# A change to a kernel

A Trainium2 kernel in Tile. Each change is traced through the code before it is run; then its result is given, and at the end why.

## The inputs

From the reference program:

~~~python
D_MODEL = 1024
BATCH = 1
SEQ = 1024
DEPTH = 2
CTX_LEN = 256
GRID_W = 64
HEAD_DIM = 64
ROPE_BASE = 10000.0
EPS = 1e-6
NEG_INF = -1e30
ATTN_SCALE = HEAD_DIM ** -0.5
Q_BLOCK = 128
N_EVEN = (DEPTH + 1) // 2
N_ODD = DEPTH // 2
A_HEADS = 8
A_KV_HEADS = 2
A_GROUP = A_HEADS // A_KV_HEADS
WINDOW = 128
A_WIDTH = A_HEADS * HEAD_DIM
B_HEADS = 4
B_VDIM = 2 * HEAD_DIM
B_WIDTH = B_HEADS * B_VDIM
EVEN_SPLITS = (A_WIDTH, A_KV_HEADS * HEAD_DIM, A_KV_HEADS * HEAD_DIM, A_WIDTH,
               B_HEADS * 2 * HEAD_DIM, B_HEADS * 2 * HEAD_DIM, B_WIDTH, B_WIDTH)
EVEN_IN = sum(EVEN_SPLITS)
G_HEADS = 4
G_DK = (D_MODEL // 2) // G_HEADS
G_DV = D_MODEL // G_HEADS
G_RANK = 16
G_TAU = 16.0
G_CHUNK = 64
ODD_SPLITS = (G_HEADS * G_DK, G_HEADS * G_DK, G_HEADS * G_DV, G_HEADS * G_DV, G_RANK, G_RANK)
ODD_IN = sum(ODD_SPLITS)
kernel_name = 'hybrid_window_diff_gla_prefix_dit'
_drawn_inputs = setup_inputs
def setup_inputs(seed: int = 0) -> dict:
    key = jax.random.key(seed)
    ks = jax.random.split(key, 32)
    f32 = jnp.float32
    def nrm(k, shape, scale):
        return jax.random.normal(k, shape, f32) * scale
    def gain(k, shape):
        return 1.0 + 0.1 * jax.random.normal(k, shape, f32)
    D = D_MODEL
    return {
        'x': nrm(ks[0], (BATCH, SEQ, D), 1.0),
        'c': nrm(ks[1], (BATCH, D), 1.0),
        'ctx': nrm(ks[2], (BATCH, CTX_LEN, D), 1.0),
        'c_ctx': nrm(ks[3], (D,), 1.0),
        'adaln_w': nrm(ks[4], (DEPTH, D, 3 * D), 0.5 * D ** -0.5),
        'adaln_b': nrm(ks[5], (DEPTH, 3 * D), 0.02),
        'norm_g': gain(ks[6], (DEPTH, D)),
        'w_out': nrm(ks[7], (DEPTH, D, D), D ** -0.5),
        'ab_w_in': nrm(ks[8], (N_EVEN, D, EVEN_IN), D ** -0.5),
        'a_q_norm': gain(ks[9], (N_EVEN, HEAD_DIM)),
        'a_k_norm': gain(ks[10], (N_EVEN, HEAD_DIM)),
        'a_sink': nrm(ks[11], (N_EVEN, A_HEADS), 0.5),
        'b_q_norm': gain(ks[12], (N_EVEN, HEAD_DIM)),
        'b_k_norm': gain(ks[13], (N_EVEN, HEAD_DIM)),
        'b_lambda_q1': nrm(ks[14], (N_EVEN, HEAD_DIM), 0.1),
        'b_lambda_k1': nrm(ks[15], (N_EVEN, HEAD_DIM), 0.1),
        'b_lambda_q2': nrm(ks[16], (N_EVEN, HEAD_DIM), 0.1),
        'b_lambda_k2': nrm(ks[17], (N_EVEN, HEAD_DIM), 0.1),
        'b_subln': gain(ks[18], (N_EVEN, B_VDIM)),
        'gla_w_in': nrm(ks[19], (N_ODD, D, ODD_IN), D ** -0.5),
        'gla_wa_f': nrm(ks[20], (N_ODD, G_RANK, G_HEADS * G_DK), G_RANK ** -0.5),
        'gla_ba_f': nrm(ks[21], (N_ODD, G_HEADS * G_DK), 0.1),
        'gla_wa_b': nrm(ks[22], (N_ODD, G_RANK, G_HEADS * G_DK), G_RANK ** -0.5),
        'gla_ba_b': nrm(ks[23], (N_ODD, G_HEADS * G_DK), 0.1),
        'gla_out_norm': gain(ks[24], (N_ODD, G_DV)),
    }
def setup_inputs(seed=0):
    import zlib
    import numpy as np
    out = dict(_drawn_inputs(seed))
    spreads = {}
    factors = {'a_q_norm': 8.0,
     'a_k_norm': 8.0,
     'a_sink': 8.0,
     'b_q_norm': 8.0,
     'b_k_norm': 8.0,
     'b_lambda_q1': 64.0,
     'b_lambda_k1': 8.0,
     'b_lambda_q2': 8.0,
     'b_lambda_k2': 5.396,
     'b_subln': 4.632,
     'gla_ba_f': 8.0,
     'gla_wa_b': 2.781,
     'gla_ba_b': 8.0,
     'gla_out_norm': 2.992}
    for name, (base, spread) in spreads.items():
        noise = np.random.default_rng([zlib.crc32(name.encode()), seed]).standard_normal(out[name].shape)
        drawn = base * np.exp(spread * noise) if base else spread * noise
        out[name] = jnp.asarray(drawn.astype(out[name].dtype))
    for name, factor in factors.items():
        out[name] = (out[name] * factor).astype(out[name].dtype)
    return out
~~~

## The kernel

This version passes the check below. Parts that the changes do not touch are left out, as marked.

~~~python
import math
from contextlib import ExitStack
import numpy as np
import concourse.bass as bass
import concourse.tile as tile
from concourse import mybir
from concourse.masks import make_identity
F32 = mybir.dt.float32
F32R = mybir.dt.float32r
BF16 = mybir.dt.bfloat16
I32 = mybir.dt.int32
AF = mybir.ActivationFunctionType
ALU = mybir.AluOpType
AX = mybir.AxisListType
PSUM = bass.MemoryType.PSUM
P = 128
D = 1024
KB = 8
NT = 10
NX = 8
# ... lines 21 to 24 left out
def f(ap):
    return ap.bitcast(F32)
def drain(g):
    for _ in g:
        pass
# ... lines 30 to 35 left out
def merge(fg, scale, bg):
    owed = 0.0
    for w in fg:
        owed += w * scale
        while owed > 0 and bg is not None:
            c = next(bg, None)
            if c is None:
                bg = None
            else:
                owed -= c
    if bg is not None:
        drain(bg)
class K:
    def __init__(self, tc, es, a):
        self.tc, self.nc, self.es, self.a = tc, tc.nc, es, a
# ... lines 51 to 54 left out
    def pool(self, name, bufs=1, **k):
        return self.es.enter_context(self.tc.tile_pool(name=name, bufs=bufs, **k))
    def st(self, pool, shape, tag, dt=F32, bufs=None):
        k = {} if bufs is None else {"bufs": bufs}
        return pool.tile(shape, dt, tag=tag, name=self.nm(tag), **k)
# ... lines 60 to 62 left out
        self.ps = self.pool("ps", space=PSUM)
# ... lines 64 to 73 left out
    def condition(self, c):
# ... lines 75 to 78 left out
        nc.scalar.activation(th, self.ccol, AF.Tanh, scale=0.5)
        sl = self.st(c, [P, KB, 2], "csl")
        nc.vector.scalar_tensor_tensor(sl, th, 1.0, self.ccol, op0=ALU.add, op1=ALU.mult)
        self.s32 = self.st(c, [P, KB, 16, 2], "s32")
        nc.vector.tensor_scalar(self.s32, sl.unsqueeze(2).to_broadcast([P, KB, 16, 2]), 0.5, None, op0=ALU.mult)
# ... lines 84 to 88 left out
            for j in range(4):
                nc.gpsimd.affine_select(out=self.sel[:, s, :], in_=self.sel[:, s, :], compare_op=ALU.not_equal,
                                        fill=1.0, base=-(32 * j + s), pattern=[[0, P]], channel_multiplier=1)
    def rsqrt(self, out, x):
        self.nc.gpsimd.tensor_tensor(out, x, self.mhalf[: x.shape[0], : x.shape[1]], op=ALU.pow)
# ... lines 94 to 115 stand in the diff
    def adaln_later(self, stage, pool):
# ... lines 117 to 123 stand in the diff
    def adaln_cols(self, layer, rows, n):
        nc, c = self.nc, self.cp
        sh = self.st(c, [P, 2, KB], f"sh{layer}")
        ga = self.st(c, [P, 2, KB], f"ga{layer}")
        for q in range(n // P):
            tp = self.st(self.ps, [P, 4, P], "T", bufs=2)
            nc.tensor.transpose(tp[:, 0, :], rows[:, q * P:(q + 1) * P], self.ident)
            tv = tp[:, 0, :].rearrange("p (j r) -> p j r", r=32)
            for j in range(4):
# ... lines 133 to 135 left out
                elif b < 2 * KB:
                    nc.vector.tensor_scalar(ga[:, :, b - KB], tv[:, j, 0:2], 1.0, self.ng[:, layer, b - KB:b - KB + 1],
                                            op0=ALU.add, op1=ALU.mult)
        return sh, ga
    def adaln_gate(self, rows, c0, n, s, pool, tag):
        nc = self.nc
        g = self.st(pool, [P, D], tag)
        for x in range(0, D, 256):
            col = 2048 + x
            j, o = (col - c0) // n, (col - c0) % n
            pb = self.st(self.ps, [P, 512], "T", bufs=2)
            nc.tensor.matmul(pb[:, 0:256], lhsT=self.sel[32 * j:32 * j + 32, s, :],
                             rhs=rows[32 * j:32 * j + 32, o:o + 256], start=True, stop=True,
                             tile_position=(32 * j, 0))
            nc.scalar.copy(g[:, x:x + 256], pb[:, 0:256])
        return g
    def norm_tile(self, pool, x, xn):
        nc = self.nc
        ss = self.st(pool, [P, 1], "nss", bufs=4)
        nc.scalar.activation(xn, x, AF.Square, accum_out=ss)
# ... lines 156 to 159 left out
        nc.vector.tensor_scalar(xn, x, r, None, op0=ALU.mult)
    def transpose_tile(self, xT, t, xn):
        nc = self.nc
        for h in range(2):
            tp = self.st(self.ps, [P, 4, P], "T", bufs=2)
            for q in range(4):
                k = 4 * h + q
                nc.tensor.transpose(tp[:, q, :], xn[:, k * P:(k + 1) * P], self.ident)
            nc.scalar.copy(xT[:, 4 * h:4 * h + 4, t * P:(t + 1) * P], tp)
    def split_h(self, pool, hp, xT, s, sh, ga):
        nc = self.nc
        for k in range(KB):
            h32 = self.st(pool, [P, 256], "h32", bufs=2)
            nc.vector.tensor_scalar(h32, xT[:, k, :], ga[:, s, k:k + 1], sh[:, s, k:k + 1], op0=ALU.mult, op1=ALU.add)
            nc.scalar.copy(hp[:, 0, k, :], h32)
            nc.vector.tensor_tensor(hp[:, 1, k, :], h32, f(hp[:, 0, k, :]), op=ALU.subtract)
    def mm3(self, ps, lhs, rhs, chunk=0, cost=0):
        nc = self.nc
        n = len(lhs)
        c = 0
        for k in range(n):
            (lh, ll), (rh, rl) = lhs[k], rhs[k]
            for m, (x, y) in enumerate(((lh, rh), (lh, rl), (ll, rh))):
                nc.tensor.matmul(ps, lhsT=x, rhs=y, start=(k == 0 and m == 0), stop=(k == n - 1 and m == 2))
                c += 1
                if chunk and c % chunk == 0:
                    yield chunk * cost
    def mm3a(self, ps, lhs, rhs):
        for _ in self.mm3(ps, lhs, rhs):
            pass
    def split(self, hi, lo, src):
        self.nc.scalar.copy(hi, src)
        self.nc.vector.tensor_tensor(lo, src, f(hi), op=ALU.subtract)
    def layer0(self):
        nc, a, tc = self.nc, self.a, self.tc
        self.hT_d = [tc.dram_tile([P, 2, KB, 256], F32, name=f"hT_d{i}") for i in range(NPAIR)]
# ... lines 196 to 201 stand in the diff
            self.lp = es.enter_context(tc.tile_pool(name="l0b", bufs=1))
            es2 = es.enter_context(ExitStack())
            self.pp = es2.enter_context(tc.tile_pool(name="l0p", bufs=1))
            with ExitStack() as es1:
# ... lines 206 to 213 stand in the diff
                sh, ga = self.adaln_cols(0, rows, 512)
                self.rope_tables(0)
                st = self.l0_state(0)
                get = (self.l0_x, lambda p: self.l0_h(p, sh, ga))
                self.st_w = None
                merge(self.l0_proj(0, st, get), 0.3, self.adaln_later(stage, ap))
            self.ap = es.enter_context(tc.tile_pool(name="l0c", bufs=1, reuse_waits="tile"))
            self.l0_consts()
            for u in range(1, 7):
                if u < 6:
                    st2 = self.l0_state(u)
                    fill = self.l0_proj(u, st2, (None, self.l0_load_h))
                    fc = 55000
                else:
                    st2 = None
                    fill = self.l0_gates()
                    fc = 26000
                att = self.l0_attn_a(u - 1, st) if u < 3 else self.l0_attn_b(u - 3, st)
                merge(att, fc / 10, fill)
                st = st2
        with ExitStack() as es:
            self.op = es.enter_context(tc.tile_pool(name="l0o", bufs=1, reuse_waits="tile"))
            self.l0_out()
    def l0_gains(self):
        nc, a = self.nc, self.a
        gn = self.gain = self.st(self.pp, [P, 8, 64], "gn")
        nc.sync.dma_start(gn, a["gains"].to_broadcast([P, 8 * 64]).rearrange("p (a d) -> p a d", a=8))
        for q in (0, 2):
            nc.vector.tensor_scalar(gn[:, 2 * q:2 * q + 2, :], gn[:, 2 * q:2 * q + 2, :], 0.125, None, op0=ALU.mult)
# ... lines 243 to 290 left out
    def l0_load_h(self, p):
        hp = self.h_tile()
        self.nc.sync.dma_start(f(hp), self.hT_d[p][:])
        return hp
    def l0_x(self, p):
        nc, a, ap = self.nc, self.a, self.ap
        self.xn[p] = []
        for i in (2 * p, 2 * p + 1):
# ... lines 299 to 301 left out
            xn = self.st(ap, [P, D], "xn", bufs=2)
            self.norm_tile(ap, x, xn)
            self.xn[p].append(xn)
    def l0_h(self, p, sh, ga):
        xT = self.st(self.ap, [P, KB, 256], "xT", bufs=1)
        for t in range(2):
            self.transpose_tile(xT, t, self.xn[p][t])
        hp = self.h_tile()
# ... lines 310 to 318 left out
    def l0_proj(self, u, st, get_h):
# ... lines 320 to 324 left out
        nxt = get_h(4)
        rhs = [(x[:, 0, 0:UC], x[:, 1, 0:UC]) for x in w]
        wg = [(x[:, 0, UC:512], x[:, 1, UC:512]) for x in w]
        pend = None
        order = (4, 0, 1, 2, 3)
        for x, p in enumerate(order):
            hp = nxt
            if x < 4:
                if pre:
                    pre(order[x + 1])
                else:
                    nxt = get_h(order[x + 1])
            yield from self.l0_gate(u, p, hp, wg)
            for t in range(2):
# ... lines 339 to 342 left out
                if t == 0 and x < 4 and pre:
                    nxt = get_h(order[x + 1])
                if pend is not None:
                    yield from pend
                pend = self.l0_qkv(famA, i, ps, st)
                next(pend)
        yield from pend
    def l0_gate(self, b, p, hp, wg):
        nc, pp = self.nc, self.pp
        ps = self.st(self.ps, [P, 512], "proj", bufs=2)
# ... lines 353 to 355 left out
        gg = self.st(pp, [P, 5, 64], "qs", bufs=4).rearrange("p a d -> p (a d)")[:, 0:256]
        nc.vector.scalar_tensor_tensor(gg, th, 1.0, ps[:, 0:256], op0=ALU.add, op1=ALU.mult)
        nc.sync.dma_start(self.g_d[:][b * P:(b + 1) * P, p * 256:(p + 1) * 256], gg)
    def l0_gates(self):
        w = [self.load_w(self.a["w_gate"], k, 256) for k in range(KB)]
        for p in range(NPAIR):
            hp = self.l0_load_h(p)
# ... lines 363 to 365 left out
    def l0_qkv(self, famA, i, ps, st):
        nc, pp, lp = self.nc, self.pp, self.lp
# ... lines 368 to 373 left out
        sq = qs()
# ... lines 375 to 382 left out
        xn = qs()
# ... lines 384 to 430 left out
    def l0_attn_a(self, g, st):
        nc, lp, ap = self.nc, self.lp, self.ap
        kk, qs, vs = st["k"], st["q"], st["v"]
        pend = None
        for i in (8, 9, 0, 1, 2, 3, 4, 5, 6, 7):
# ... lines 436 to 440 left out
            for hp in range(2):
                S = self.st(self.ps, [P, 1536], "S")
                pos = []
                for hh in range(2):
                    base = hh * n
                    order = band + [8, 9] if (hh == 1 and nb == 3) else [8, 9] + band
# ... lines 447 to 477 left out
                es = self.st(ap, [P, 2], "aes", bufs=4)
# ... lines 479 to 492 left out
                pend = self.l0_attn_a2(g, i, hp, blocks, pos, hi, lo, wts, vs)
        yield from pend
    def l0_attn_a2(self, g, i, hp, blocks, pos, hi, lo, wts, vs):
        nc, lp, ap = self.nc, self.lp, self.ap
# ... lines 497 to 511 left out
        O = self.st(self.ps, [P, 512], "O")
# ... lines 513 to 524 left out
    def l0_attn_b(self, h, st):
        nc, lp, ap = self.nc, self.lp, self.ap
        kk, qs, vs = st["k"], st["q"], st["v"]
        pend = None
        post = []
        for p in (4, 0, 1, 2, 3):
# ... lines 531 to 533 left out
            pair = dict(p=p, h=h, kc0=kc0, n=n, nb=nb, wts=[], z1=[], vs=vs)
            for t in range(2):
# ... lines 536 to 538 left out
                for s in range(2):
                    S = self.st(self.ps, [P, 1536], "S")
                    rows = slice(64 * s, 64 * s + 64)
# ... lines 542 to 570 left out
                pend = self.l0_attn_b2(pair, t, hi, lo, post)
        yield from pend
        for x in post:
            yield from x
    def l0_attn_b2(self, pair, t, hi, lo, post):
        nc, lp, ap = self.nc, self.lp, self.ap
        nb, wts, vs = pair["nb"], pair["wts"], pair["vs"]
        for j in range(nb // 2):
            if t == 0:
                wts.append(self.st(ap, [P, 2, 2, 256], "wt", F32R, bufs=5))
            tp = self.st(self.ps, [P, 4, P], "T", F32R, bufs=2)
            for b in range(2):
                for x, src in enumerate((hi, lo)):
                    nc.tensor.transpose(tp[:, 2 * b + x, :], src[:, (2 * j + b) * P:(2 * j + b + 1) * P], self.identr)
            (nc.vector.tensor_copy if j % 3 == 2 else nc.scalar.copy)(
                wts[j][:, :, :, t * P:(t + 1) * P], f(tp).rearrange("p (b x) q -> p b x q", b=2))
            yield 0.08
        if t == 0:
            return
        O = self.st(self.ps, [P, 512], "O")
        Ov = O[:, 0:256]
        for b in range(nb):
            v = vs[pair["kc0"] // P + b]
# ... lines 594 to 597 left out
            if b % 2:
                yield 0.03
        sc = self.st(ap, [P, 512], "sc", bufs=2)
        o32, sq = sc[:, 0:256], sc[:, 256:512]
# ... lines 602 to 612 stand in the diff
        for t in range(2):
            nc.vector.scalar_tensor_tensor(rs[:, t:t + 1], sp[:, t:t + 1], 1.0 / 128, pair["z1"][t], op0=ALU.mult,
# ... lines 615 to 624 stand in the diff
                             stop=True)
        y = dg[:, 256:512]
        nc.vector.scalar_tensor_tensor(y, o32, self.subln, bp[:, 0:256], op0=ALU.mult, op1=ALU.mult)
        nc.sync.dma_start(self.oT_d[:][512 + h * P:512 + (h + 1) * P, p * 256:(p + 1) * 256], y)
        yield 0
    def load_wout(self, layer, pool):
        out = []
        for k in range(KB):
            raw = self.st(pool, [P, D], "woraw", bufs=2)
            self.nc.sync.dma_start(raw, self.a["w_out"][layer, k * P:(k + 1) * P, :])
            w = self.st(pool, [P, 2, D], "wo", F32R, bufs=KB)
            self.split(w[:, 0, :], w[:, 1, :], raw)
            out.append(w)
        return out
    def out_tile(self, wo, hl, gt, res, dst):
        nc = self.nc
        for h in range(2):
            ps = self.st(self.ps, [P, 512], "proj", bufs=2)
            sl = slice(512 * h, 512 * h + 512)
            self.mm3a(ps, [(hl[:, 0, k, :], hl[:, 1, k, :]) for k in range(KB)], [(x[:, 0, sl], x[:, 1, sl]) for x in wo])
            nc.vector.tensor_tensor(dst[:, sl], ps, gt[:, sl], op=ALU.mult)
            nc.vector.tensor_tensor(dst[:, sl], dst[:, sl], res[:, sl], op=ALU.add)
    def l0_out(self):
        nc, a = self.nc, self.a
        op = self.op
        wo = self.load_wout(0, op)
        self.h1_d = [self.tc.dram_tile([P, 2, KB, 256], F32, name=f"h1_d{i}") for i in range(NPAIR)]
        rows0 = self.st(op, [P, 256], "ar")
# ... lines 653 to 659 stand in the diff
                i = 2 * p + t
                cols = slice(i * P, (i + 1) * P)
                o = self.st(op, [P, KB, P], "oo", bufs=2)
                nc.sync.dma_start(o, self.oT_d[:][:, cols].rearrange("(b p) q -> p b q", p=P))
                g = self.st(op, [P, KB, P], "og", bufs=2)
                nc.sync.dma_start(g, self.g_d[:][:, cols].rearrange("(b p) q -> p b q", p=P))
                x = self.st(op, [P, D], "xin", bufs=2)
                src = a["x"][i * P:(i + 1) * P, :] if i < NX else a["ctx"][(i - NX) * P:(i - NX + 1) * P, :]
                nc.sync.dma_start(x, src)
                nc.vector.scalar_tensor_tensor(o, o, 0.5, g, op0=ALU.mult, op1=ALU.mult)
                hl = self.st(op, [P, 2, KB, P], "ohl", F32R, bufs=2)
                self.split(hl[:, 0], hl[:, 1], o)
                x1 = self.st(op, [P, D], "x1", bufs=2)
                self.out_tile(wo, hl, gts[0 if i < NX else 1], x, x1)
                if i < NX:
# ... lines 675 to 783 stand in the diff
        nc.sync.dma_start(self.onb, self.a["onorm"].to_broadcast([P, 256]))
        self.tri = []
        one = self.st(lp, [P, P], "kmt", bufs=3)
        nc.gpsimd.memset(one, 1.0)
        for s in (1, -1):
            m = self.st(lp, [P, P], f"tri{s}", I32)
            nc.gpsimd.affine_select(out=m, in_=one, compare_op=ALU.is_ge, fill=0.0, base=0, pattern=[[s, P]],
                                    channel_multiplier=-s)
            self.tri.append(m)
        self.abuf = []
        for i in range(2):
            t = self.st(lp, [P, 2, P], f"abuf{i}")
            nc.gpsimd.memset(t, 0.0)
            self.abuf.append(t)
    def load_w1(self, src, k, ncols):
        nc, lp = self.nc, self.lp
        raw = self.st(lp, [P, ncols], "wraw", bufs=2)
        nc.sync.dma_start(raw, src[:, k, :])
        w = self.st(lp, [P, 2, ncols], "w", F32R, bufs=9)
# ... lines 803 to 823 stand in the diff
                    nc.scalar.copy(kT[:, cols], ps[:, 0:256])
            for t in range(2):
                i = 2 * p + t
# ... lines 827 to 848 stand in the diff
            nc.vector.tensor_tensor(q, qT, e[:, 0:NX * P], op=ALU.mult)
            e2 = self.st(lp, [P, NT * P], "E", bufs=1)
            nc.scalar.activation(e2, Dt, AF.Exp, scale=-1.0 / 16)
            k = self.st(lp, [P, NT * P], f"km{d}")
# ... lines 853 to 858 stand in the diff
        for x in range(NT - 1):
            for d in range(2):
                n = orders[d][x]
                nx = orders[d][x + 1]
                tp = self.st(self.ps, [P, 512], "T", bufs=2)
                nc.tensor.transpose(tp[:, 0:P], km[d][:, n * P:(n + 1) * P], self.ident)
                kt = self.st(lp, [P, P], "kmt", bufs=3)
                nc.scalar.copy(kt, tp[:, 0:P])
                ds = self.st(self.ps, [P, 1536], "S")
                nc.tensor.matmul(ds[:, 0:256], lhsT=kt, rhs=vs[n], start=True, stop=True)
                u = self.st(lp, [P, 256], f"U{d}", bufs=2)
# ... lines 870 to 882 stand in the diff
            av = aps[:, 0:256].rearrange("p (d t) -> p d t", d=2)
            for d in range(2):
                nc.tensor.matmul(av[:, d, :], lhsT=km[d][:, bl], rhs=qm[d][:, bl], start=True, stop=True)
            ab = self.abuf[n % 2]
            for d in range(2):
                nc.vector.copy_predicated(ab[:, d, :], self.tri[d], av[:, d, :])
            at = self.st(lp, [P, P], "at", bufs=2)
            nc.vector.tensor_tensor(at, ab[:, 0, :], ab[:, 1, :], op=ALU.add)
            O = self.st(self.ps, [P, 512], "O")
            Ov = O[:, 0:256]
            nc.tensor.matmul(Ov, lhsT=qm[0][:, bl], rhs=T[0][n], start=True, stop=False)
            nc.tensor.matmul(Ov, lhsT=qm[1][:, bl], rhs=T[1][n], start=False, stop=False)
            nc.tensor.matmul(Ov, lhsT=at, rhs=vs[n], start=False, stop=True)
            sq = self.st(lp, [P, 256], "osq", bufs=1)
            ss = self.st(lp, [P, 1], "oss", bufs=4)
            nc.scalar.activation(sq, Ov, AF.Square, accum_out=ss)
            ms = self.st(lp, [P, 1], "oms", bufs=4)
            nc.vector.tensor_scalar(ms, ss, 1.0 / 256, EPS, op0=ALU.mult, op1=ALU.add)
            r = self.st(lp, [P, 1], "orr", bufs=4)
            self.rsqrt(r, ms)
            y = self.st(lp, [P, 256], "oy", bufs=2)
# ... lines 904 to 909 stand in the diff
        rows1 = self.st(op, [P, 768], "ar1")
        nc.sync.dma_start(rows1, self.r1_d[:])
        self.make_sel(op)
        gt = self.adaln_gate(rows1, 0, 768, 0, op, "gt")
        for i in range(NX):
            y = self.st(op, [P, D], "yin", bufs=2)
            nc.sync.dma_start(y, self.y_d[:][i * P:(i + 1) * P, :])
            x = self.st(op, [P, D], "xin", bufs=2)
            nc.sync.dma_start(x, self.x1_d[:][i * P:(i + 1) * P, :])
            hl = self.st(op, [P, 2, KB, P], "ohl", F32R, bufs=2)
            for hh in range(2):
                tp = self.st(self.ps, [P, 4, P], "T", bufs=2)
# ... lines 922 to 925 left out
                nc.scalar.copy(hl[:, 0, sl, :], tp)
                nc.vector.tensor_tensor(hl[:, 1, sl, :], tp, f(hl[:, 0, sl, :]), op=ALU.subtract)
            o = self.st(op, [P, D], "fo", bufs=2)
            self.out_tile(wo, hl, gt, x, o)
            nc.sync.dma_start(a["out"][i * P:(i + 1) * P, :], o)
def _head_perm():
    r = np.arange(16)
    return np.concatenate([r, 32 + r, 16 + r, 48 + r])
def layout(inputs):
    g = {k: np.asarray(v) for k, v in inputs.items()}
    hp = _head_perm()
# ... lines 937 to 950 left out
    def ph(m):
        n = m.shape[1] // 64
        return m.reshape(D, n, 64)[:, :, hp].reshape(D, n * 64)
    gates = np.concatenate([ga, gb], 1)
    units = []
    for u in range(2):
        units.append(kt(np.concatenate([ph(qa[:, 256 * u:256 * u + 256]), ph(ka[:, 64 * u:64 * u + 64]),
                                        va[:, 64 * u:64 * u + 64], gates[:, P * u:P * u + P]], 1)))
    for h in range(4):
        s = slice(128 * h, 128 * h + 128)
        units.append(kt(np.concatenate([ph(qb[:, s]), ph(kb[:, s]), vb[:, s], gates[:, P * (h + 2):P * (h + 3)]], 1)))
    o["w_unit"] = np.ascontiguousarray(np.stack(units))
    o["w_gate"] = np.ascontiguousarray(kt(gates[:, 6 * P:]))
    sw = np.concatenate([np.arange(32, 64), np.arange(32)])
    gl = []
    for nme in ("a_q_norm", "a_k_norm", "b_q_norm", "b_k_norm"):
        v = g[nme][0][hp]
        gl += [v, v[sw]]
    o["gains"] = np.ascontiguousarray(np.stack(gl).reshape(1, 512))
    o["lam"] = np.ascontiguousarray(np.concatenate(
        [g["b_lambda_q1"][0], g["b_lambda_k1"][0], g["b_lambda_q2"][0], g["b_lambda_k2"][0]]).reshape(1, 256))
    o["sink"] = np.ascontiguousarray(g["a_sink"].reshape(1, 8))
    o["subln"] = np.ascontiguousarray(g["b_subln"].reshape(128, 1))
    w = g["gla_w_in"][0]
    wq, wk, wv, wg, wr = w[:, :512], w[:, 512:1024], w[:, 1024:2048], w[:, 2048:3072], w[:, 3072:]
    o["w_head"] = np.ascontiguousarray(np.stack([kt(np.concatenate(
        [wq[:, 128 * h:128 * h + 128], wk[:, 128 * h:128 * h + 128], wv[:, 256 * h:256 * h + 256],
         wg[:, 256 * h:256 * h + 256]], 1)) for h in range(4)]))
# ... lines 979 to 986 stand in the diff
    ar = (pos // 64).astype(np.float32)[:, None] * inv[None]
    ac = (pos % 64).astype(np.float32)[:, None] * inv[None]
    cos = np.concatenate([np.cos(ar), np.cos(ac)] * 2, 1)
    sin = np.concatenate([-np.sin(ar), -np.sin(ac), np.sin(ar), np.sin(ac)], 1)
    o["rope"] = np.ascontiguousarray(
        np.stack([cos, sin]).astype(np.float32).reshape(2, NX, P, 64).transpose(2, 0, 1, 3))
    return o
def build(nc, aps):
    with tile.TileContext(nc, schedule_with_timeline_sim=True) as tc:
# ... lines 996 to 1003 stand in the diff
    import concourse.bacc as _bacc
    from concourse.bass_utils import run_bass_kernel_spmd as _run
    nc = _bacc.Bacc("TRN2", target_bir_lowering=False, num_devices=1)
    ins = layout(inputs)
# ... lines 1008 to 1010 left out
    aps["out"] = nc.dram_tensor("out", (D, D), F32, kind="ExternalOutput").ap()
    build(nc, aps)
    r = _run(nc, [arrays], core_ids=[0])
    return r.results[0]["out"].reshape(1, D, D)
~~~

## The check

Each version is built for the chip and then run in the instruction-level simulator with its race detector on. The run must end, and the outputs must be finite and agree with the reference within bounds. A version can fail by a data race, a semaphore race, a deadlock, NaN or inf, wrong values, a read of memory that it has not written, or a refusal by the build. The simulator fills memory that was never written with NaN and refuses most reads of bytes that still belong to an earlier tile. Tile gives a tile its slot at its first write; tiles of one tag take their slots in the order in which the code first writes them, while other ready work may be reordered; a deadlock over slots is found when the kernel is built.

## Change 1, to the kernel above

~~~diff
--- before.py
+++ after.py
@@ -94,22 +94,24 @@
     def adaln_rows(self, layer, c0, n, stage, per, psum, out_pool, tag):
         nc, a = self.nc, self.a
         ps = psum()
-        br = stage(n)
+        br = self.st(out_pool, [P, n], "arb")
         for j in range(4):
             nc.sync.dma_start(br[32 * j:32 * j + 32, :],
                               a["adaln_b"][layer:layer + 1, c0 + n * j:c0 + n * (j + 1)].to_broadcast([32, n]))
         for k in range(KB):
+            yield 860 * n / 512
+            w = {}
             for j0 in range(0, 4, per):
-                yield 215 * per * n / 512
-                w = stage(per * n)
-                nc.sync.dma_start(w, a["adaln_w"][layer, k * P:(k + 1) * P, c0 + n * j0:c0 + n * (j0 + per)])
-                for j in range(j0, j0 + per):
-                    for x in range(0, n, 512):
-                        e = min(n, x + 512)
-                        nc.tensor.matmul(ps[32 * j:32 * j + 32, x:e],
-                                         lhsT=self.s32[:, k, :, :].rearrange("p a b -> p (a b)"),
-                                         rhs=w[:, n * (j - j0) + x:n * (j - j0) + e], start=(k == 0),
-                                         stop=(k == KB - 1), tile_position=(0, 32 * j))
+                t = stage(per * n)
+                nc.sync.dma_start(t, a["adaln_w"][layer, k * P:(k + 1) * P, c0 + n * j0:c0 + n * (j0 + per)])
+                for j in range(per):
+                    w[j0 + j] = t[:, n * j:n * j + n]
+            for x in range(0, n, 512):
+                e = min(n, x + 512)
+                for j in range(4):
+                    nc.tensor.matmul(ps[32 * j:32 * j + 32, x:e],
+                                     lhsT=self.s32[:, k, :, :].rearrange("p a b -> p (a b)"), rhs=w[j][:, x:e],
+                                     start=(k == 0), stop=(k == KB - 1), tile_position=(0, 32 * j))
         rows = self.st(out_pool, [P, n], tag)
         nc.vector.tensor_tensor(rows, ps[:, 0:n], br, op=ALU.add)
         return rows
@@ -117,7 +119,7 @@
         psum = lambda: self.st(self.ps, [P, 1536], "S")
         rows = yield from self.adaln_rows(0, 2048, 256, stage, 4, psum, pool, "ar")
         self.nc.sync.dma_start(self.r0_d[:], rows)
-        rows = yield from self.adaln_rows(1, 0, 768, stage, 2, psum, pool, "ar1")
+        rows = yield from self.adaln_rows(1, 0, 768, stage, 1, psum, pool, "ar1")
         self.nc.sync.dma_start(self.r1_d[:], rows)
         self.sh1, self.ga1 = self.adaln_cols(1, rows, 768)
         yield 1300
@@ -196,6 +198,11 @@
         self.oT_d = tc.dram_tile([D, NT * P], F32, name="oT_d")
         self.g_d = tc.dram_tile([D, NT * P], F32, name="g_d")
         self.x1_d = tc.dram_tile([D, D], F32, name="x1_d")
+        self.D_d = tc.dram_tile([P, 8, NT * P], F32, name="D_d")
+        self.y_d = tc.dram_tile([D, D], F32, name="y_d")
+        self.tot = self.st(self.cp, [P, 8, NT], "tot")
+        self.mid = self.st(self.cp, [P, 8, NT], "mid")
+        self.alpha = self.st(self.cp, [P, 8, NT], "alpha")
         self.r0_d = tc.dram_tile([P, 256], F32, name="r0_d")
         self.r1_d = tc.dram_tile([P, 768], F32, name="r1_d")
         with ExitStack() as es:
@@ -206,8 +213,8 @@
                 ap = self.ap = es1.enter_context(tc.tile_pool(name="l0a", bufs=1))
                 self.condition(ap)
                 self.l0_gains()
-                stage = lambda n: self.st(ap, [P, 2048], "aw", bufs=2)[:, 0:n]
-                g = self.adaln_rows(0, 0, 512, stage, 4, lambda: self.st(self.ps, [P, 512], "O"), ap, "ar")
+                stage = lambda n: self.st(ap, [P, 1024], "aw", bufs=4)[:, 0:n]
+                g = self.adaln_rows(0, 0, 512, stage, 2, lambda: self.st(self.ps, [P, 512], "O"), ap, "ar")
                 rows = ret(g)
                 self.xn = {}
                 self.l0_x(4)
@@ -602,11 +609,11 @@
         nc.scalar.copy(o32, Ov)
         nc.scalar.activation(sq, Ov, AF.Square)
         rr = self.st(ap, [P, 2], "brr", bufs=2)
-        post.append(self.b_post1(pair, sq, rr))
-        post.append(self.b_post2(pair, o32, rr))
-    def b_post1(self, pair, sq, rr):
+        post.append(self.b_post1(pair, O, sq, rr))
+        post.append(self.b_post2(pair, O, o32, rr))
+    def b_post1(self, pair, O, sq, rr):
         nc, ap = self.nc, self.ap
-        sp = self.st(self.ps, [P, 512], "T", bufs=2)
+        sp = O[:, 256:258]
         for t in range(2):
             nc.tensor.matmul(sp[:, t:t + 1], lhsT=sq[:, t * P:(t + 1) * P], rhs=self.ones[:, 0:1], start=True, stop=True)
         rs = self.st(ap, [P, 2], "brs", bufs=2)
@@ -615,10 +622,10 @@
                                            op1=ALU.add)
         self.rsqrt(rr, rs)
         yield 0
-    def b_post2(self, pair, o32, rr):
+    def b_post2(self, pair, O, o32, rr):
         nc, ap, p, h = self.nc, self.ap, pair["p"], pair["h"]
         dg = self.st(ap, [P, 512], "sc2", bufs=1)
-        bp = self.st(self.ps, [P, 512], "T", bufs=2)
+        bp = O
         for t in range(2):
             nc.vector.tensor_scalar(dg[:, t * P:(t + 1) * P], self.ident, rr[:, t:t + 1], None, op0=ALU.mult)
             nc.tensor.matmul(bp[:, t * P:(t + 1) * P], lhsT=self.ones, rhs=dg[:, t * P:(t + 1) * P], start=True,
@@ -653,7 +660,16 @@
         nc.sync.dma_start(rows0, self.r0_d[:])
         self.make_sel(op)
         gts = [self.adaln_gate(rows0, 2048, 256, s, op, f"gt{s}") for s in range(2)]
-        pend = []
+        self.decay_consts(op)
+        pend, dec = [], []
+        def step():
+            for g in list(dec):
+                if next(g, None) is None:
+                    dec.remove(g)
+            xT, t, xn, p = pend.pop(0)
+            hp = self.l0_next(op, xT, t, xn, p)
+            if hp is not None:
+                dec.append(self.decay(op, p, hp))
         for p in (4, 0, 1, 2, 3):
             xT = self.st(op, [P, KB, 256], "xT", bufs=1)
             for t in range(2):
@@ -675,109 +691,109 @@
                     nc.sync.dma_start(self.x1_d[:][i * P:(i + 1) * P, :], x1)
                 xn = self.st(op, [P, D], "xn", bufs=1)
                 self.norm_tile(op, x1, xn)
-                if pend:
-                    pend.pop(0)()
-                pend.append(lambda xT=xT, t=t, xn=xn, p=p: self.l0_next(op, xT, t, xn, p))
+                pend.append((xT, t, xn, p))
+                while len(pend) > 1:
+                    step()
         while pend:
-            pend.pop(0)()
+            step()
+        for g in dec:
+            drain(g)
+        self.decay_alpha(op)
     def l0_next(self, op, xT, t, xn, p):
         self.transpose_tile(xT, t, xn)
         if t == 1:
             hp = self.st(op, [P, 2, KB, 256], "hp", F32R, bufs=1)
             self.split_h(op, hp, xT, 0 if p < 4 else 1, self.sh1, self.ga1)
             self.nc.sync.dma_start(self.h1_d[p][:], f(hp))
+            return hp
+    def decay_consts(self, op):
+        nc, a = self.nc, self.a
+        wr = self.st(op, [P, KB, 64], "wr")
+        nc.gpsimd.memset(wr, 0.0)
+        nc.sync.dma_start(wr.rearrange("p k (a c) -> p k a c", a=2)[:, :, :, 0:16],
+                          a["w_r"].rearrange("p k (a c) -> p k a c", a=2))
+        self.wrs = self.st(op, [P, 2, KB, 64], "wrs", F32R)
+        self.split(self.wrs[:, 0], self.wrs[:, 1], wr)
+        wa = self.wa = self.st(op, [64, 512], "wa")
+        nc.sync.dma_start(wa[0:16, :], a["wa_f"])
+        nc.sync.dma_start(wa[16:17, :], a["ba"][0:1, :])
+        nc.sync.dma_start(wa[32:48, :], a["wa_b"])
+        nc.sync.dma_start(wa[48:49, :], a["ba"][1:2, :])
+        self.smask = self.st(op, [P, 2048], "smask", BF16)
+        nc.gpsimd.memset(self.smask, 1.0)
+        nc.gpsimd.memset(self.smask.rearrange("p (n t) -> p n t", t=P)[:, :, 0:1], 0.0)
+    def decay(self, op, p, hp):
+        nc = self.nc
+        ps = self.st(self.ps, [P, 512], "O")
+        self.mm3a(ps[0:64, 0:256], [(self.wrs[:, 0, k, :], self.wrs[:, 1, k, :]) for k in range(KB)],
+                  [(hp[:, 0, k, :], hp[:, 1, k, :]) for k in range(KB)])
+        rT = self.st(op, [64, 256], "rT", bufs=1)
+        nc.gpsimd.memset(rT, 1.0)
+        for r in (0, 32):
+            nc.scalar.copy(rT[r:r + 16, :], ps[r:r + 16, 0:256])
+        yield 1
+        if p == 4:
+            self.tc.keep_in_program_order(nc.scalar.preload_act_table_set("natural_log_exp_and_others"))
+        za = self.st(self.ps, [P, 1536], "S")
+        zb = self.st(self.ps, [P, 512], "O")
+        for hd in range(8):
+            r = 32 * (hd % 2)
+            z = za[:, 256 * hd:256 * hd + 256] if hd < 6 else zb[:, 256 * hd - 1536:256 * hd - 1280]
+            nc.tensor.matmul(z, lhsT=self.wa[r:r + 17, (hd // 2) * P:(hd // 2 + 1) * P], rhs=rT[r:r + 17, :],
+                             start=True, stop=True)
+        ab = self.st(op, [P, 2048], "zab", bufs=1)
+        la = self.st(op, [P, 2048], "zla", bufs=1)
+        for z, c0, c1 in ((za, 0, 1536), (zb, 1536, 2048)):
+            nc.scalar.activation(ab[:, c0:c1], z, AF.Abs)
+            nc.vector.tensor_scalar(la[:, c0:c1], z, 0.0, None, op0=ALU.min)
+        nc.scalar.activation(ab, ab, AF.Exp, scale=-1.0)
+        nc.scalar.activation(ab, ab, AF.Ln, bias=1.0)
+        nc.gpsimd.tensor_tensor(la, la, ab, op=ALU.subtract)
+        B = self.st(op, [P, 2048], "zab", bufs=1)
+        nc.vector.tensor_tensor_scan(B, self.smask, la, 0.0, op0=ALU.mult, op1=ALU.add)
+        B4 = B.rearrange("p (e n t) -> p e n t", e=8, n=2)
+        nc.vector.tensor_copy(self.tot[:, :, 2 * p:2 * p + 2], B4[:, :, :, P - 1])
+        Bd = B.rearrange("p (h d t) -> p h d t", h=4, d=2)[:, :, 1, :]
+        nc.gpsimd.tensor_tensor(Bd, la.rearrange("p (h d t) -> p h d t", h=4, d=2)[:, :, 1, :], Bd, op=ALU.subtract)
+        nc.vector.tensor_copy(self.mid[:, :, 2 * p:2 * p + 2], B4[:, :, :, 63])
+        for e in range(8):
+            nc.vector.tensor_tensor(B4[:, e], B4[:, e],
+                                    self.mid[:, e, 2 * p:2 * p + 2].unsqueeze(2).to_broadcast([P, 2, P]), op=ALU.subtract)
+        nc.sync.dma_start(self.D_d[:][:, :, 256 * p:256 * p + 256], B.rearrange("p (e t) -> p e t", e=8))
+    def decay_alpha(self, op):
+        nc = self.nc
+        for h in range(4):
+            tf, mf = self.tot[:, 2 * h, :], self.mid[:, 2 * h, :]
+            tb, mb = self.tot[:, 2 * h + 1, :], self.mid[:, 2 * h + 1, :]
+            af = self.alpha[:, 2 * h, :]
+            nc.vector.tensor_tensor(af, tf, mf, op=ALU.subtract)
+            nc.vector.tensor_tensor(af[:, 0:7], af[:, 0:7], mf[:, 1:8], op=ALU.add)
+            nc.vector.tensor_tensor(af[:, 8:9], af[:, 8:9], mf[:, 9:10], op=ALU.add)
+            nc.vector.tensor_tensor(af[:, 9:10], af[:, 9:10], mf[:, 0:1], op=ALU.add)
+            ab2 = self.alpha[:, 2 * h + 1, :]
+            t2 = self.st(op, [P, NT], "t2", bufs=2)
+            nc.vector.tensor_tensor(t2, tb, mb, op=ALU.add)
+            nc.vector.tensor_tensor(ab2[:, 1:10], t2[:, 0:9], mb[:, 1:10], op=ALU.subtract)
+            nc.vector.memset(ab2[:, 0:1], 0.0)
+        fl = self.alpha.rearrange("p e n -> p (e n)")
+        nc.scalar.activation(fl, fl, AF.Exp, scale=1.0 / 16)
     def get_h1(self, pool, p, bufs=2):
         hp = self.st(pool, [P, 2, KB, 256], "h", F32R, bufs=bufs)
         self.nc.sync.dma_start(f(hp), self.h1_d[p][:])
         return hp
     def layer1(self):
-        nc, a, tc = self.nc, self.a, self.tc
-        self.D_d = [[tc.dram_tile([P, NT * P], F32, name=f"D_d{h}{d}") for d in range(2)] for h in range(4)]
-        self.y_d = tc.dram_tile([D, D], F32, name="y_d")
         with ExitStack() as es:
-            self.gp = es.enter_context(tc.tile_pool(name="l1c", bufs=1, reuse_waits="tile"))
-            with ExitStack() as es2:
-                self.rp = es2.enter_context(tc.tile_pool(name="l1r", bufs=1, reuse_waits="tile"))
-                self.l1_decay()
-            with ExitStack() as es2:
-                self.lp = es2.enter_context(tc.tile_pool(name="l1g", bufs=1, reuse_waits="tile"))
-                self.l1_consts()
-                for h in range(4):
-                    self.l1_head(h)
+            self.lp = es.enter_context(self.tc.tile_pool(name="l1g", bufs=1, reuse_waits="tile"))
+            self.l1_consts()
+            st = {}
+            drain(self.l1_proj(0, st))
+            for h in range(1, 5):
+                st2 = {}
+                merge(self.gla(h - 1, st), 70000 / 26, self.l1_proj(h, st2) if h < 4 else None)
+                st = st2
         with ExitStack() as es:
-            self.op = es.enter_context(tc.tile_pool(name="l1o", bufs=1, reuse_waits="tile"))
+            self.op = es.enter_context(self.tc.tile_pool(name="l1o", bufs=1, reuse_waits="tile"))
             self.l1_out()
-    def l1_decay(self):
-        nc, a = self.nc, self.a
-        rp, gp = self.rp, self.gp
-        wr = self.st(rp, [P, KB, 64], "wr")
-        nc.vector.memset(wr, 0.0)
-        nc.sync.dma_start(wr.rearrange("p k (a c) -> p k a c", a=2)[:, :, :, 0:16],
-                          a["w_r"].rearrange("p k (a c) -> p k a c", a=2))
-        wrs = self.st(rp, [P, 2, KB, 64], "wrs", F32R)
-        nc.scalar.copy(wrs[:, 0], wr)
-        nc.vector.tensor_tensor(wrs[:, 1], wr, f(wrs[:, 0]), op=ALU.subtract)
-        wa = self.st(rp, [64, 512], "wa")
-        nc.sync.dma_start(wa[0:16, :], a["wa_f"])
-        nc.sync.dma_start(wa[32:48, :], a["wa_b"])
-        ba = self.st(rp, [P, 2, 4], "ba")
-        nc.sync.dma_start(ba, a["ba"])
-        msk = self.st(rp, [P, NT * P], "smask")
-        nc.gpsimd.memset(msk, 1.0)
-        nc.gpsimd.memset(msk.rearrange("p (n t) -> p n t", t=P)[:, :, 0:1], 0.0)
-        rT = self.st(rp, [64, NT * P], "rT")
-        for p in (4, 0, 1, 2, 3):
-            hp = self.get_h1(rp, p)
-            ps = self.st(self.ps, [P, 512], "proj", bufs=2)
-            self.mm3a(ps[0:64, 0:256], [(wrs[:, 0, k, :], wrs[:, 1, k, :]) for k in range(KB)],
-                     [(hp[:, 0, k, :], hp[:, 1, k, :]) for k in range(KB)])
-            nc.scalar.copy(rT[:, 256 * p:256 * p + 256], ps[0:64, 0:256])
-        nc.scalar.preload_act_table_set("natural_log_exp_and_others")
-        self.mid = self.st(gp, [P, 4, 2, NT], "mid")
-        self.tot = self.st(gp, [P, 4, 2, NT], "tot")
-        for h in range(4):
-            for d in range(2):
-                ab = self.st(rp, [P, NT * P], "zab", bufs=2)
-                mn = self.st(rp, [P, NT * P], "zmn", bufs=2)
-                for c0 in range(0, NT * P, 512):
-                    c1 = min(c0 + 512, NT * P)
-                    z = self.st(self.ps, [P, 512], "O" if (c0 // 512) % 2 else "T", bufs=1 if (c0 // 512) % 2 else 2)
-                    zz = z[:, 0:c1 - c0]
-                    nc.tensor.matmul(zz, lhsT=wa[32 * d:32 * d + 16, h * P:(h + 1) * P],
-                                     rhs=rT[32 * d:32 * d + 16, c0:c1], start=True, stop=True)
-                    nc.scalar.activation(ab[:, c0:c1], zz, AF.Abs, bias=ba[:, d, h:h + 1])
-                    nc.vector.tensor_scalar(mn[:, c0:c1], zz, ba[:, d, h:h + 1], 0.0, op0=ALU.add, op1=ALU.min)
-                nc.scalar.activation(ab, ab, AF.Exp, scale=-1.0)
-                nc.scalar.activation(ab, ab, AF.Ln, bias=1.0)
-                la = self.st(rp, [P, NT * P], "zla", bufs=2)
-                nc.gpsimd.tensor_tensor(la, mn, ab, op=ALU.subtract)
-                B = self.st(rp, [P, NT * P], "zB", bufs=2)
-                nc.vector.tensor_tensor_scan(B, msk, la, 0.0, op0=ALU.mult, op1=ALU.add)
-                Bv = B.rearrange("p (n t) -> p n t", t=P)
-                nc.scalar.copy(self.tot[:, h, d, :], Bv[:, :, P - 1])
-                if d == 1:
-                    nc.gpsimd.tensor_tensor(B, la, B, op=ALU.subtract)
-                nc.scalar.copy(self.mid[:, h, d, :], Bv[:, :, 63])
-                Dt = self.st(rp, [P, NT * P], "zD", bufs=2)
-                nc.vector.tensor_tensor(Dt.rearrange("p (n t) -> p n t", t=P), Bv,
-                                        self.mid[:, h, d, :].unsqueeze(2).to_broadcast([P, NT, P]), op=ALU.subtract)
-                nc.sync.dma_start(self.D_d[h][d][:], Dt)
-        self.alpha = self.st(gp, [P, 4, 2, NT], "alpha")
-        for h in range(4):
-            tf, mf = self.tot[:, h, 0, :], self.mid[:, h, 0, :]
-            tb, mb = self.tot[:, h, 1, :], self.mid[:, h, 1, :]
-            af = self.alpha[:, h, 0, :]
-            nc.vector.tensor_tensor(af, tf, mf, op=ALU.subtract)
-            nc.vector.tensor_tensor(af[:, 0:7], af[:, 0:7], mf[:, 1:8], op=ALU.add)
-            nc.vector.tensor_tensor(af[:, 8:9], af[:, 8:9], mf[:, 9:10], op=ALU.add)
-            nc.vector.tensor_tensor(af[:, 9:10], af[:, 9:10], mf[:, 0:1], op=ALU.add)
-            ab2 = self.alpha[:, h, 1, :]
-            t2 = self.st(rp, [P, NT], "t2", bufs=2)
-            nc.vector.tensor_tensor(t2, tb, mb, op=ALU.add)
-            nc.vector.tensor_tensor(ab2[:, 1:10], t2[:, 0:9], mb[:, 1:10], op=ALU.subtract)
-            nc.vector.memset(ab2[:, 0:1], 0.0)
-        nc.scalar.activation(self.alpha.rearrange("p h d n -> p (h d n)"), self.alpha.rearrange("p h d n -> p (h d n)"),
-                             AF.Exp, scale=1.0 / 16)
     def l1_consts(self):
         nc, lp = self.nc, self.lp
         self.onb = self.st(lp, [P, 256], "onb")
@@ -803,21 +819,26 @@
         nc.scalar.copy(w[:, 0], raw)
         nc.vector.tensor_tensor(w[:, 1], raw, f(w[:, 0]), op=ALU.subtract)
         return w
-    def l1_head(self, h):
+    def l1_proj(self, h, st):
         nc, lp = self.nc, self.lp
         w = [self.load_w1(self.a["w_head"][h], k, 768) for k in range(KB)]
-        qT = self.st(lp, [P, NX * P], "qT")
-        kT = self.st(lp, [P, NT * P], "kT")
-        vs, gs = [None] * NT, [None] * NX
-        for p in (4, 0, 1, 2, 3):
-            hp = self.get_h1(lp, p)
+        qT = st["q"] = self.st(lp, [P, NX * P], "qT")
+        kT = st["k"] = self.st(lp, [P, NT * P], "kT")
+        vs, gs = st["v"], st["g"] = [None] * NT, [None] * NX
+        order = (4, 0, 1, 2, 3)
+        nxt = self.get_h1(lp, 4)
+        for x, p in enumerate(order):
+            hp = nxt
+            if x < 4:
+                nxt = self.get_h1(lp, order[x + 1])
             hr = [(hp[:, 0, k, :], hp[:, 1, k, :]) for k in range(KB)]
             cols = slice(256 * p, 256 * p + 256)
             for b in range(2):
                 if b == 0 and p == 4:
                     continue
                 ps = self.st(self.ps, [P, 512], "proj", bufs=2)
-                self.mm3a(ps[:, 0:256], [(x[:, 0, b * P:b * P + P], x[:, 1, b * P:b * P + P]) for x in w], hr)
+                yield from self.mm3(ps[:, 0:256], [(y[:, 0, b * P:b * P + P], y[:, 1, b * P:b * P + P]) for y in w], hr,
+                                    6, 109)
                 if b == 0:
                     nc.scalar.mul(qT[:, cols], ps[:, 0:256], 128 ** -0.5)
                 else:
@@ -827,22 +848,22 @@
                 n = 512 if i < NX else 256
                 ps = self.st(self.ps, [P, 512], "proj", bufs=2)
                 tl = slice(t * P, t * P + P)
-                self.mm3a(ps[:, 0:n], [(hp[:, 0, k, tl], hp[:, 1, k, tl]) for k in range(KB)],
-                         [(x[:, 0, 256:256 + n], x[:, 1, 256:256 + n]) for x in w])
-                vs[i] = self.st(lp, [P, 256], "v", bufs=12)
+                yield from self.mm3(ps[:, 0:n], [(hp[:, 0, k, tl], hp[:, 1, k, tl]) for k in range(KB)],
+                                    [(y[:, 0, 256:256 + n], y[:, 1, 256:256 + n]) for y in w], 3, 0.42 * n)
+                vs[i] = self.st(lp, [P, 256], "v", bufs=16)
                 nc.scalar.copy(vs[i], ps[:, 0:256])
                 if i < NX:
                     th = self.st(lp, [P, 256], "gth", bufs=1)
                     nc.scalar.activation(th, ps[:, 256:512], AF.Tanh, scale=0.5)
-                    gs[i] = self.st(lp, [P, 256], "gg", bufs=9)
+                    gs[i] = self.st(lp, [P, 256], "gg", bufs=12)
                     nc.vector.scalar_tensor_tensor(gs[i], th, 1.0, ps[:, 256:512], op0=ALU.add, op1=ALU.mult)
-        self.gla(h, qT, kT, vs, gs)
-    def gla(self, h, qT, kT, vs, gs):
+    def gla(self, h, st):
         nc, lp = self.nc, self.lp
+        qT, kT, vs, gs = st["q"], st["k"], st["v"], st["g"]
         qm, km = [], []
         for d in range(2):
             Dt = self.st(lp, [P, NT * P], "D", bufs=1)
-            nc.sync.dma_start(Dt, self.D_d[h][d][:])
+            nc.sync.dma_start(Dt, self.D_d[:][:, 2 * h + d, :])
             e = self.st(lp, [P, NT * P], "E", bufs=1)
             nc.scalar.activation(e[:, 0:NX * P], Dt[:, 0:NX * P], AF.Exp, scale=1.0 / 16)
             q = self.st(lp, [P, NX * P], f"qm{d}")
@@ -853,6 +874,7 @@
             nc.vector.tensor_tensor(k, kT, e2, op=ALU.mult)
             qm.append(q)
             km.append(k)
+            yield 0
         orders = [[8, 9] + list(range(8)), [9, 8] + list(range(7, -1, -1))]
         T = [{}, {}]
         U = [None, None]
@@ -870,13 +892,14 @@
                 if U[d] is None:
                     nc.vector.tensor_copy(u, ds[:, 0:256])
                 else:
-                    al = self.alpha[:, h, d, orders[d][x - 1]:orders[d][x - 1] + 1]
+                    al = self.alpha[:, 2 * h + d, orders[d][x - 1]:orders[d][x - 1] + 1]
                     nc.vector.scalar_tensor_tensor(u, U[d], al, ds[:, 0:256], op0=ALU.mult, op1=ALU.add)
                 U[d] = u
                 if nx < NX:
                     t = self.st(lp, [P, 256], f"Ts{d}", bufs=8)
-                    nc.gpsimd.tensor_scalar(t, u, self.alpha[:, h, d, n:n + 1], 0.0, op0=ALU.mult, op1=ALU.add)
+                    nc.gpsimd.tensor_scalar(t, u, self.alpha[:, 2 * h + d, n:n + 1], 0.0, op0=ALU.mult, op1=ALU.add)
                     T[d][nx] = t
+                yield 1
         for n in range(NX):
             bl = slice(n * P, (n + 1) * P)
             aps = self.st(self.ps, [P, 512], "T", bufs=2)
@@ -904,6 +927,7 @@
             nc.vector.scalar_tensor_tensor(y, Ov, r, self.onb, op0=ALU.mult, op1=ALU.mult)
             nc.vector.scalar_tensor_tensor(y, y, 0.5, gs[n], op0=ALU.mult, op1=ALU.mult)
             nc.sync.dma_start(self.y_d[:][bl, 256 * h:256 * h + 256], y)
+            yield 1
     def l1_out(self):
         nc, a, op = self.nc, self.a, self.op
         wo = self.load_wout(1, op)
@@ -979,8 +1003,7 @@
     o["w_r"] = np.ascontiguousarray(kt(wr))
     o["wa_f"] = np.ascontiguousarray(g["gla_wa_f"][0])
     o["wa_b"] = np.ascontiguousarray(g["gla_wa_b"][0])
-    ba = np.stack([g["gla_ba_f"][0], g["gla_ba_b"][0]])
-    o["ba"] = np.ascontiguousarray(ba.reshape(2, 4, P).transpose(2, 0, 1))
+    o["ba"] = np.ascontiguousarray(np.stack([g["gla_ba_f"][0], g["gla_ba_b"][0]]))
     o["onorm"] = np.ascontiguousarray(g["gla_out_norm"].reshape(1, 256))
     pos = np.arange(D)
     inv = (np.float32(10000.0) ** (-np.arange(16, dtype=np.float32) / np.float32(16))).astype(np.float32)
@@ -996,8 +1019,7 @@
         with ExitStack() as es:
             k = K(tc, es, aps)
             k.constants()
-            with tc.manual_schedule(engines={mybir.EngineType.PE}):
-                k.layer0()
+            k.layer0()
             k.layer1()
     return k
 def kernel(**inputs):
~~~

### Trace

1. Hunks in order.
- `adaln_rows`: `br` gets tag "arb". All `stage` tiles of one k are loaded before that k's matmuls, j innermost.
- `adaln_later`: layer 1 uses `per` 1.
- `layer0`: new `D_d`, `y_d`, `tot`, `mid`, `alpha`. Tag "aw" becomes [P,1024] with bufs=4, first call `per` 2.
- `b_post1`, `b_post2`: PSUM work moves from "T" tiles into the pair's `O` tile.
- `l0_out`: `decay_consts`, `step`, `decay`, `decay_alpha` replace `l1_decay`. They use PSUM "O" and "S" and SBUF "rT", "zab", "zla", "smask", "wa", "wrs".
- `layer1`: `gla(h-1)` is merged with `l1_proj(h)`; "v" bufs 16, "gg" bufs 12, "qT", "kT" single slot.
- `layout`: `ba` becomes [2,512]. `build`: the manual PE schedule is removed.

2. "aw" slots. Live tiles per k: call 1 (n=512, per 2) has two of 1024 columns; call 2 (n=256, per 4) has one of 1024; call 3 (n=768, per 1) has four of 768. Four slots hold the worst case, and every width is at most 1024. Each j writes its own quadrant `32*j`, so `start=(k == 0)` clears only its own group. x=0 and x=512 lie in different banks of "S". The accumulation is sound.

3. "arb" has one slot, used in three calls. Each `br` is last read by the `tensor_tensor` ending its call, before the next call's DMA in code order. `adaln_later` holds "S" across yields, but it merges with `l0_proj(0)`, whose printed lines take no "S". No cycle appears here.

4. Does holding `O` until the posts run block the next pair? `O` of pair p is now released only after `b_post2`. The posts are queued at the end of `l0_attn_b2` with t=1. The next `O` is first written in `l0_attn_b2` of the next pair, t=1. The lines that may drain `post` inside the loop are left out (542 to 570). In either code order, the posts need `sq`, `o32`, `z1`, "brr", "brs" and "sc2", none of which waits on the next `O`. The matmuls do not share tags with later work, so Tile can issue them first. No certain cycle follows from the printed lines.

5. Values in the posts. `sp = O[:, 256:258]` uses `start=True`, which clears bits, not data, and `o32` and `sq` were already copied out of `Ov`. `b_post2` overwrites `O[:, 0:256]` with `start=True`, after the copies by tile dependency. `y` reads `bp[:, 0:256]`, fully written by t=0 and t=1. The values hold.

6. `step` and generator order. `decay(p)` is created at the step for (p, t=1). Its first half runs at the next step, its second half one step later, and `hp` of the next pair is allocated after that in the same step. For p=3 the final `drain(g)` runs both halves. "hp" (one slot) is read in the first half, which precedes the next allocation. `ps` ("O") is released by the two copies before `zb` takes the slot. "zab": `ab` dies at the GpSimd subtract before `B` is written. These slot orders close.

7. Initialisation in `decay`. `rT` is set to 1.0, then rows 0:16 and 32:48 are copied from `ps`; rows 16 and 48 remain 1.0. `wa` rows 0:17 and 32:49 are written by four DMAs, the bias from `ba[0:1]` and `ba[1:2]`. The matmuls read `wa[r:r + 17]` and `rT[r:r + 17]` only. `tot` and `mid` columns 0 to 9 are filled by p=4,0,1,2,3 before `decay_alpha`. Index `hd = 2h + d` matches `2 * h + d` in `gla`. No unwritten byte is read.

8. The eight matmuls of `decay`, by hand. `r = 32 * (hd % 2)`, and a bank holds 512 fp32 columns.
- hd=0: operands at partitions 0:17, output `za[:, 0:256]`, first bank of "S".
- hd=1: operands at partitions 32:49, output `za[:, 256:512]`, same bank.
- hd=2 and 3: rows 0 and 32, columns 512:768 and 768:1024, second bank.
- hd=6 and 7: rows 0 and 32, `zb[:, 0:256]` and `zb[:, 256:512]`, one bank.
Each output spans 128 partitions, so all four quadrants are shared.

9. Are hd=0 and hd=1 kept apart? The Trainium skill, page "TensorE: Matmul & The Clock Gate", states that the row tile follows the operands' start partition and that matmuls in distinct row groups run concurrently, starting a few nanoseconds apart. So hd=0 is row tile 0 and hd=1 is row tile 32. The Trainium skill, page "PSUM — Partial Sum Buffer", states that different row tiles must not access one bank at once, that software must separate them, and that such writes raise the collision error. Between the two matmuls stands no other instruction. Their columns are disjoint, so no data dependency links them, and two TensorE instructions under Tile get queue order only. The removed `l1_decay` gave every such matmul a fresh `z` tile, so the release waits separated them; those waits are gone. Nothing printed separates the two writes: a PSUM bank conflict, first at p=4, on every schedule that issues them adjacently.

10. Operand legality in `decay`. GpSimd touches only SBUF (`rT`, `la`, `ab`, `Bd`). `tensor_scalar(la, z, ...)` has one PSUM input. The scan's inputs both start at partition 0. `preload_act_table_set` wrapped in `keep_in_program_order` is not defined in the printed lines.

11. Space in "l0o", per partition: "wo" 64 KiB, "woraw" 8, "gt" 8, "oo", "og", "xin", "x1" 32, "ohl" 16, "xT" 8, "xn" 4, "hp" 16, "h32" 2, "ar" 1, giving 159. New: "wr" 2, "wrs" 4, "wa" 2, "smask" 4, "rT" 1, "zab" 8, "zla" 8, giving 29. The sum is 188 KiB plus `sel` and constants that are left out, against about 208. For "l1g": "w" 54, "h" 32, "v" 16, "gg" 12, "Ts" 16, q/k/D/E tiles 37, others about 21, near 188. Neither total can be completed, and neither shows an overflow.

12. Layer 1 merge. The first two yields of `gla` have weight 0, so both `qm` and `km` are built before `l1_proj(h)` starts, freeing "qT" and "kT". Each later yield owes 2692. Pair 4 costs 436 + 2×860, the other pairs 872 + 2×1720 = 4312. After 18 yields the fill has covered 48460, more than the whole projection of about 19400. So code order allocates ten new "v" tiles while ten old ones are live until the n loop: 20 against 16 slots, and 16 "gg" against 12. The seventh new `vs` write waits for old `vs[n]` releases in the n loop. That loop needs "T", "O", "at", "Ts", "oy", none taken by `l1_proj`, so Tile may reorder it ahead. A deadlock here is possible but not shown.

13. Weighing. The slot shortfalls of steps 4 and 12 would be met at build, but they dissolve if ready work is reordered, so they are possible only. The conflict of step 9 follows from printed lines, four pairs per `decay` call. The forecast is a PSUM bank conflict between row tiles 0 and 32 in `decay`, with a slot deadlock as second candidate.

Verdict before the run: it fails with a data race (chance of passing: 20 in 100).

### Result

The version failed with a data race.

~~~text
PsumBankConflict: PSUM bank conflict (core 0): PE WRITE(S_2861_12589) and the earlier PE WRITE(S_2861_12589) both use PSUM bank 5, partitions 0-31, and nothing orders them: the earlier instruction is PE instruction #6307 and engine PE is only synchronized with PE instructions through #6250. PSUM collision: two Tensor Engine matmuls from different row tiles (stationary operands at SBUF partitions 0 and 32, tiling mode 32x128) write the same PSUM bank quadrant (partitions 0-127 and 0-127) without ordering. The PE array runs different row tiles of one tiling mode concurrently; on trn2 this is NRT error 1004 (PSUM_COLLISION) at 4 or more fp32 columns per matmul and silently wrong sums at 1-2 columns.
Prior Instruction I-12591 :  PE Matmult wait:S[Activation_49]>=1179 out=[dt.float32@S_2861_12589_set:[[1536, 128], [1, 256]]] in=[dt.float32@rT_2846_12497_set:[[256, 17], [1, 256]], dt.float32@wa_2784_12110_set:[[512, 17], [1, 128]]] start_tensor_calc=True stop_tensor_calc=True tile_size=(32, 128) tile_position=(0, 0) 
Current Instruction I-12592 :  PE Matmult wait:S[Activation_49]>=1180 out=[dt.float32@S_2861_12589_set+256:[[1536, 128], [1, 256]]] in=[dt.float32@rT_2846_12497_set+8192:[[256, 17], [1, 256]], dt.float32@wa_2784_12110_set+16384:[[512, 17], [1, 128]]] start_tensor_calc=True stop_tensor_calc=True tile_size=(32, 128) tile_position=(32, 0) 
~~~

## Trying a fix

Step 9 found this fault. The message's S_2861_12589, bank 5, is `za`; I-12591 is `hd` 0 at tile_position (0, 0), writing columns 0:256, and I-12592 is `hd` 1 at (32, 0), writing at +256. Each bank must receive a single row tile.

~~~diff
--- before.py
+++ after.py
@@ -737,14 +737,19 @@
         za = self.st(self.ps, [P, 1536], "S")
         zb = self.st(self.ps, [P, 512], "O")
+        banks = [za[:, 0:512], za[:, 512:1024], za[:, 1024:1536], zb[:, 0:512]]
         for hd in range(8):
             r = 32 * (hd % 2)
-            z = za[:, 256 * hd:256 * hd + 256] if hd < 6 else zb[:, 256 * hd - 1536:256 * hd - 1280]
+            c = 256 * ((hd // 2) % 2)
+            z = banks[2 * (hd // 4) + hd % 2][:, c:c + 256]
             nc.tensor.matmul(z, lhsT=self.wa[r:r + 17, (hd // 2) * P:(hd // 2 + 1) * P], rhs=rT[r:r + 17, :],
                              start=True, stop=True)
         ab = self.st(op, [P, 2048], "zab", bufs=1)
         la = self.st(op, [P, 2048], "zla", bufs=1)
-        for z, c0, c1 in ((za, 0, 1536), (zb, 1536, 2048)):
-            nc.scalar.activation(ab[:, c0:c1], z, AF.Abs)
-            nc.vector.tensor_scalar(la[:, c0:c1], z, 0.0, None, op0=ALU.min)
+        abv = ab.rearrange("p (a b d t) -> p a b d t", a=2, b=2, d=2)
+        lav = la.rearrange("p (a b d t) -> p a b d t", a=2, b=2, d=2)
+        for i, bank in enumerate(banks):
+            z = bank.rearrange("p (b t) -> p b t", b=2)
+            nc.scalar.activation(abv[:, i // 2, :, i % 2, :], z, AF.Abs)
+            nc.vector.tensor_scalar(lav[:, i // 2, :, i % 2, :], z, 0.0, None, op0=ALU.min)
         nc.scalar.activation(ab, ab, AF.Exp, scale=-1.0)
         nc.scalar.activation(ab, ab, AF.Ln, bias=1.0)
~~~

The four banks now hold `hd` pairs 0/2, 1/3, 4/6 and 5/7, each pair from one row tile, and the evacuation puts every block back at column 256 * `hd`. No tile or byte is added; four more evacuation instructions per call are. The build passed before, so the slot deadlock of step 12 did not occur. What remains is layer 1 and the final values, never reached, and a changed schedule; a pass is likely. Chance of passing: 80 in 100.

The patched version passed the check.

The run confirms that one row tile per bank, inside `za` and `zb`, passes the check with finite, matching outputs; it was not run on a chip. It cures the fault and keeps overlap between banks, at the price of eight evacuation instructions per call where there were four. The try's "Each bank must receive a single row tile" is too strict, since a wait between the two row tiles would also do.

## Why change 1 failed

Different row tiles must not write one PSUM bank at once, and software has to separate them: so the Trainium skill, page "PSUM — Partial Sum Buffer". In the passing kernel, `l1_decay` issued three matmuls per head and direction, each into its own `z` tile, so slot reuse ordered any shared bank. A chip would be harmed too (not run): at 256 columns, both the page and the message give error 1004.

The trace in hindsight. The forecast was right, and steps 8 and 9 decided it. Step 12 is false in "Pair 4 costs 436 + 2×860" and in "more than the whole projection of about 19400". `merge` subtracts whole chunks, 6×109 = 654 and 3×0.42×n, so pair 4 costs 4×654 + 2×8×322.56 = 7777 and each other pair 8×654 + 2×8×645.12 = 15554, about 69990 in all. After 18 yields about 48460 is issued, near 69%. By then six new "v" and four new "gg" tiles have been written. So "20 against 16 slots" and the 16 "gg" are wrong: even with all ten old "v" tiles counted it is 16 against 16, and 12 "gg" against 12. That ten old "v" tiles are live until the n loop is false too, since `vs[8]` and `vs[9]` are last read at x=1. For the same reason the seventh new `vs` write need not wait for a release in the n loop, as the step says it does. The message comes from the run, so the build found no slot deadlock and no overflow, which settles steps 4, 11 and 12. Steps 4 and 11 rested on left-out lines. In step 4, "The matmuls do not share tags with later work" is false: they write into the pair's `O`, whose tag the next pair's `O` takes. Step 13 repeats the shortfall of step 12, which the counts above do not give. The patched version passed, so no second fault stood behind the first in layer 1 or in the values.

To carry over. When several small-K matmuls are packed into one PSUM tile, list for each 512-column bank the start partitions of the operands that write it. Two different row tiles of one tiling mode must not write one bank quadrant unordered: give them separate banks, or put a wait or an explicit drain between them.
